# A change to a kernel

A Trainium2 kernel in raw Bass. Each change is traced through the code before it is run; then its result is given, and at the end why.

## The inputs

From the reference program:

~~~python
D_MODEL = 1024
BATCH = 1
SEQ = 512
DEPTH = 4
DEC_BATCH = 1
DEC_SEQ = 32
PAST_LEN = 256
CHUNK = 64
EPS = 1e-6
NEG_INF = -1e30
MIXER_PATTERN = ('gla', 'band_attn', 'rglru')
GLA_HEADS = 4
GLA_DK = D_MODEL // 2 // GLA_HEADS
GLA_DV = D_MODEL // GLA_HEADS
GLA_GATE_RANK = 16
GLA_GATE_TAU = 16.0
GLA_IN = 2 * GLA_HEADS * GLA_DK + 2 * GLA_HEADS * GLA_DV
ATT_HEADS = 16
ATT_DH = D_MODEL // ATT_HEADS
ATT_PREV_CHUNKS = 8
ATT_BAND = ATT_PREV_CHUNKS * CHUNK
ATT_MAX_REL = 128
LRU_WIDTH = ((4 * D_MODEL // 3 + 255) // 256) * 256
LRU_BLOCKS = 16
LRU_BLOCK = LRU_WIDTH // LRU_BLOCKS
CONV_WIDTH = 4
LRU_C = 8.0
D_FF = ((8 * D_MODEL // 3 + 255) // 256) * 256
kernel_name = 'hybrid_streaming_encoder_step'
~~~

The reference program's inputs, by name, type and shape:

~~~text
x_prompt: float32 [1, 512, 1024]
x_sample: float32 [1, 32, 1024]
state_l0_gla: float32 [1, 4, 128, 256]
cache_l1_k: float32 [1, 256, 16, 64]
cache_l1_v: float32 [1, 256, 16, 64]
state_l2_h: float32 [1, 1536]
state_l2_conv: float32 [1, 3, 1536]
state_l3_gla: float32 [1, 4, 128, 256]
l0_norm_mix: float32 [1024]
l0_gla_w_in: float32 [1024, 3072]
l0_gla_w_gate_a: float32 [1024, 16]
l0_gla_w_gate_b: float32 [16, 512]
l0_gla_b_gate: float32 [512]
l0_gla_head_norm: float32 [256]
l0_gla_w_out: float32 [1024, 1024]
l0_norm_ffn: float32 [1024]
l0_ffn_w_in: float32 [1024, 5632]
l0_ffn_w_out: float32 [2816, 1024]
l1_norm_mix: float32 [1024]
l1_att_w_qkv: float32 [1024, 3072]
l1_att_rel_bias: float32 [16, 257]
l1_att_w_out: float32 [1024, 1024]
l1_norm_ffn: float32 [1024]
l1_ffn_w_in: float32 [1024, 5632]
l1_ffn_w_out: float32 [2816, 1024]
l2_norm_mix: float32 [1024]
l2_lru_w_in: float32 [1024, 3072]
l2_lru_conv_w: float32 [4, 1536]
l2_lru_conv_b: float32 [1536]
l2_lru_w_rgate: float32 [16, 96, 96]
l2_lru_b_rgate: float32 [1536]
l2_lru_w_igate: float32 [16, 96, 96]
l2_lru_b_igate: float32 [1536]
l2_lru_lambda: float32 [1536]
l2_lru_w_out: float32 [1536, 1024]
l2_norm_ffn: float32 [1024]
l2_ffn_w_in: float32 [1024, 5632]
l2_ffn_w_out: float32 [2816, 1024]
l3_norm_mix: float32 [1024]
l3_gla_w_in: float32 [1024, 3072]
l3_gla_w_gate_a: float32 [1024, 16]
l3_gla_w_gate_b: float32 [16, 512]
l3_gla_b_gate: float32 [512]
l3_gla_head_norm: float32 [256]
l3_gla_w_out: float32 [1024, 1024]
l3_norm_ffn: float32 [1024]
l3_ffn_w_in: float32 [1024, 5632]
l3_ffn_w_out: float32 [2816, 1024]
final_norm: float32 [1024]
~~~

## The kernel

This version passes the check below. Parts that the changes do not touch are left out, as marked.

~~~python
from contextlib import ExitStack
import concourse.bass as bass
from concourse import mybir
F32 = mybir.dt.float32
F32R = mybir.dt.float32r
U32 = mybir.dt.uint32
ALU = mybir.AluOpType
ACT = mybir.ActivationFunctionType
AX = mybir.AxisListType
ds = bass.ds
P = 128
D_MODEL, SEQ, DEC_SEQ, PAST = 1024, 512, 32, 256
TOK = SEQ + DEC_SEQ
HALF = TOK // 2
XT = D_MODEL // P
EPS = 1e-6
NEG_INF = -1e30
GLA_HEADS, GLA_DK, GLA_DV, GATE_RANK, GATE_TAU = 4, 128, 256, 16, 16.0
CHUNK = 64
NCHUNK = SEQ // CHUNK
QT = SEQ // P
VT = GLA_DV // P
ATT_HEADS, ATT_DH, MAX_REL = 16, 64, 128
PAIRS = ATT_HEADS // 2
REL = 2 * MAX_REL + 1
BT_ROW = SEQ + P
CT = PAST // P
# ... lines 28 to 35 stand in the diff
NGROUP = LT // GT
CPAD = CONV_W - 1
# ... lines 38 to 42 left out
CH = CW // 2
# ... lines 44 to 54 left out
FT = D_FF // P
FH = FT // 2
KMAX = 12
# ... lines 58 to 65 left out
    at, out = 0, {}
# ... lines 67 to 73 left out
MIXERS = ["gla", "att", "lru", "gla"]
MIX_BLOCKS = {"gla": 1 + 6 * GLA_HEADS, "att": 3 * PAIRS, "lru": 2 * LT}
MIX_OUT_K = {"gla": XT, "att": XT, "lru": LT}
# ... lines 77 to 83 stand in the diff
    return base, at
def encoder_step(nc, d, o, layers=4):
    base, total_blocks = schedule(layers)
    stat_of, n_stat = {}, 0
# ... lines 88 to 94 left out
    last = layers - 1
    ctx = ExitStack()
    with ctx:
        def sb(name, shape, dt=F32, c=ctx):
            return c.enter_context(nc.sbuf_tensor(name, shape, dt))
        def sem(name):
            return ctx.enter_context(nc.semaphore(name))
# ... lines 102 to 105 left out
        w_hi = [sb(f"w_hi{s}", [P, KMAX, P], F32R) for s in range(2)]
        w_lo = [sb(f"w_lo{s}", [P, KMAX, P], F32R) for s in range(2)]
        ident = sb("ident", [P, P])
        mean_x = sb("mean_x", [P, 1])
        mean_h = sb("mean_h", [P, P])
        eps = sb("eps", [P, 1])
# ... lines 112 to 116 left out
        rms5 = sb("rms5", [P, QT + 1])
        row_sq = sb("row_sq", [P, QT + 1])
        inv5 = sb("inv5", [P, QT + 1])
        rstd = sb("rstd", [P, TOK])
# ... lines 121 to 137 left out
        def make_gla(a):
# ... lines 139 to 145 left out
            b.update(low=a("gla_low", [2 * GATE_RANK, TOK]), wb=a("gla_wb", [2 * GATE_RANK, GLA_HEADS * GLA_DK]),
# ... lines 147 to 149 left out
                     y_hi=a("gla_y_hi", [P, XT, TOK], F32R))
# ... lines 151 to 166 left out
        def make_lru(a):
            b = {n: a("lru_" + n, [P, GT, CW]) for n in ("xc", "r", "i", "t", "a")}
            b.update(gate=a("lru_gate", [P, GT, TOK]), xp=[a(f"lru_xp{c}", [P, CW + CPAD + 1]) for c in range(2)],
                     gate_w=a("lru_gate_w", [P, 2, len(GATE_LIST), P]),
                     tail=a("lru_tail", [P, 8, LT]), y_hi=a("lru_y_hi", [P, LT, TOK], F32R))
            with ExitStack() as c:
                b["h"] = sb("lru_h", [P, LT, TOK], F32, c)
            b["y_lo"] = a("lru_y_lo", [P, LT, TOK], F32R)
# ... lines 175 to 181 stand in the diff
        aux = [ctx.enter_context(nc.psum_tensor(f"aux{i}", [P, 2, 512], F32)) for i in range(2)]
        A0, A1, A2, A3 = (aux[i // 2][:, i % 2, :] for i in range(4))
        def halves(ap):
            return ap.rearrange("p (a n) -> p a n", a=2)
        def one(t, m, cols=slice(0, TOK), rows=slice(0, P)):
            return t[rows, ds(m, 1), cols].rearrange("p a n -> p (a n)")
        bias_dram = nc.dram_tensor("bias_scratch", (ATT_HEADS, BT_ROW), F32).ap()
        s_vec, s_rel, s_bs = sem("vec_rows_in"), sem("rel_in"), sem("bias_stored")
        s_xr, s_g0 = [sem(f"x_rows_in{t}") for t in range(QT + 1)], sem("first_gain_in")
        s_wz, s_xs, s_x0a, s_rsq = sem("warm_zero"), sem("x_sample"), sem("x_start_act"), sem("row_squares")
# ... lines 192 to 194 left out
        s_hi, s_lo, s_mm, s_free = sem("w_hi"), sem("w_lo"), sem("block_done"), sem("block_read")
        s_xt, s_x0, s_xhi, s_xlo = sem("x_turned"), sem("x_start"), sem("xg_hi"), sem("xg_lo")
        s_xsq, s_xad, s_sq = sem("x_square"), sem("square_added"), sem("squares_summed")
        s_st1, s_rms, s_inv, s_st2, s_rstd = (sem(n) for n in ("mean_mm", "rms", "inv_rms", "inv_spread", "inv_ready"))
        s_sg, s_h, s_hhi, s_hlo = sem("ffn_silu"), sem("ffn_h"), sem("h_hi"), sem("h_lo")
        s_wb, s_gm, s_z, s_abs, s_exp, s_ln, s_mn, s_g, s_b, s_e, s_df, s_ekd = (sem("gla_" + n) for n in (
            "gate_b_in", "gate_mm", "z", "abs", "exp", "ln", "min", "g", "cumsum", "exps", "diff", "exp_kd"))
        s_qe, s_ke, s_kd, s_vtm, s_vte, s_kdm, s_kde, s_atm, s_ate, s_um, s_s, s_om, s_oe, s_sil = (sem("gla_" + n) for n in (
            "qe", "ke", "kd", "v_turned", "v_rows", "kd_turned", "kd_rows", "scores", "masked", "outer", "state",
            "o_mm", "o_read", "silu"))
        s_asm = sem("gla_sample_scores")
        s_at0, s_sin, s_sout, s_hst, s_hrt, s_hn, s_on, s_yv, s_yhi, s_ylo = (sem("gla_" + n) for n in (
            "at_zero", "state_in", "state_out", "head_mean", "head_rms", "head_inv", "o_normed", "y", "y_hi", "y_lo"))
        s_bt = [sem(f"att_bias_in{c}") for c in range(2)]
        s_kc = [sem(f"att_cache_in{c}") for c in range(2)]
        s_btm, s_tm, s_te, s_kvo, s_sm, s_sc, s_p, s_iv, s_pn, s_ptm, s_pte, s_pvm, s_ahi, s_alo = (
# ... lines 211 to 227 stand in the diff
        def heads_at(n):
            return [(h, n - GLA_STEPS * h) for h in range(GLA_HEADS) if 0 <= n - GLA_STEPS * h < 3 * GLA_STEPS]
        def due(n, first, every):
# ... lines 231 to 243 left out
        def gain(name, m):
            return vec_a[:, ds(m + COL_A[name], 1)]
        def norm_after(i, what):
            if what == "mix_out":
                return f"l{i}_norm_ffn"
            return f"l{i + 1}_norm_mix" if i < last else "final_norm"
        def norm_no(i, name):
            if name == "mix_out":
                return stat_of[i, "ffn"]
            return stat_of[i + 1, "mix"] if i < last else stat_of["final"]
        def next_k(i, name):
            n = ORDER.index(name) + 1
            if n < len(ORDER):
                return {"mix_out": MIX_OUT_K[MIXERS[i]], "up0": XT, "down0": FH, "up1": XT, "down1": FH}[ORDER[n]]
            if i == last:
                return None
            return "low" if MIXERS[i + 1] == "gla" else XT
        def split_tiles(i, name):
            return XT * (1 + 2 * i + (name == "down1"))
        X_BANKS = [slot[m // 2][:, m % 2, :] for m in range(4)] + [A0, A1, A2, A3]
# ... lines 264 to 266 left out
        def _(sp):
# ... lines 268 to 278 left out
            def load(b, par, src, kt):
                if not (isinstance(b, int) and b < 2):
                    sp.wait_ge(s_lo, b - 1)
                sp.dma_start(raw[par][:, 0:kt, :], src).then_inc(s_raw[par], 16)
# ... lines 283 to 297 left out
            for i in range(layers):
# ... lines 299 to 331 left out
                elif kind == "att":
                    w = w3(pre + "att_w_qkv")
                    wo_att = w3(pre + "att_w_out")
                    def load_pair(j):
# ... lines 336 to 339 left out
                        for dst, name in ((AT["kc"], "cache_l1_k"), (AT["vc"], "cache_l1_v")):
                            src = d[name].rearrange("a (c p) h e -> (a p) c (h e)", p=P)
                            sp.dma_start(dst[j % 2][:, :, :], src[:, :, j * P:(j + 1) * P]).then_inc(s_kc[j % 2], 16)
                    def store_kv(j):
                        sp.wait_ge(s_te, 3 * j + 3)
                        for n, src in ((4, AT["k_t"]), (5, AT["v_t"])):
                            dst = o[n].rearrange("a (t p) h e -> (a p) t (h e)", p=P)
                            sp.dma_start(dst[:, :, j * P:(j + 1) * P], src[:, 0:QT, :]).then_inc(s_kvo, 16)
                            dst = o[n + 2].rearrange("a t h e -> (a t) (h e)")
                            sp.dma_start(dst[:, j * P:(j + 1) * P], src[0:DEC_SEQ, QT, :]).then_inc(s_kvo, 16)
                    def load_part(n):
# ... lines 351 to 359 stand in the diff
                    sp.wait_ge(s_bs, 16)
# ... lines 361 to 367 stand in the diff
                        if n % 3 == 1 and 1 <= n // 3 - 1 <= PAIRS:
                            store_kv(n // 3 - 2)
# ... lines 370 to 380 left out
                b0, kt = base[i, "mix_out"], MIX_OUT_K[kind]
# ... lines 382 to 385 left out
                if kind == "lru":
                    sp.wait_ge(s_tlr, 1)
                    for n, r0, r1 in ((9, 0, 3), (11, 3, 6), (8, 6, 7), (10, 7, 8)):
                        dst = (o[n][0] if r1 <= 6 else o[n]).rearrange("c (n p) -> (c n) p", p=P)
                        sp.dma_start(dst, LR["tail_rows"][r0 * LT:r1 * LT, :]).then_inc(s_tlo, 16)
                wi, wo = w3(pre + "ffn_w_in"), w3(pre + "ffn_w_out")
                for hf in range(2):
                    b0 = base[i, f"up{hf}"]
                    with sp.Fori(0, FH) as t:
                        for j in range(2):
                            load(b0 + t * 2 + j, (b0 + j) % 2, wi[:, :, ds(t * P + (j * D_FF + hf * FH * P), P)], XT)
                    b0 = base[i, f"down{hf}"]
                    with sp.Fori(0, XT // 2) as m2:
# ... lines 399 to 412 stand in the diff
            act.dma_start(raw[0][:, 0, :].rearrange("p (k n) -> p k n", k=XT), w3("l0_gla_w_gate_a")).then_inc(s_raw[0], 16)
            def split(b, par, kt):
                if kt is None:
                    return
                act.wait_ge(s_raw[par], (b - par) * 8 + 16)
                if not (isinstance(b, int) and b < 2):
                    act.wait_ge(s_mm, b - 1)
                if kt == "low":
                    act.activation(w_hi[par][:, 0:XT, 0:GATE_RANK], raw[par][:, 0, :].rearrange("p (k n) -> p k n", k=XT),
                                   ACT.Copy).then_inc(s_hi, 1)
                else:
                    act.activation(w_hi[par][:, 0:kt, :], raw[par][:, 0:kt, :], ACT.Copy).then_inc(s_hi, 1)
            def xg_split(m, norm):
                act.activation(one(xg_hi, m), one(x, m), ACT.Copy, scale=gain(norm, m)).then_inc(s_xhi, 1)
            def x_square(k, m, par, first=False):
# ... lines 428 to 439 left out
            def stat(k):
                act.wait_ge(s_st1, k)
                act.activation(rms5[:, :], A2[:, 480:481 + QT], ACT.Sqrt, bias=eps[:, 0:1]).then_inc(s_rms, 1)
# ... lines 443 to 573 left out
            def attention(i, b0):
# ... lines 575 to 625 left out
                def step(j, n):
                    if j >= 2 and n < 8:
                        pair_step(j - 2, PAIR_STEPS + n)
                    pair_step(j - 1, n)
                split(b0 + 1, (b0 + 1) % 2, XT)
                stat(stat_of[i, "mix"])
                split(b0 + 2, b0 % 2, XT)
                split(b0 + 3, (b0 + 1) % 2, XT)
                for j in range(1, PAIRS):
# ... lines 635 to 646 stand in the diff
                    act.wait_ge(s_free, b0 + lru_x(n) + 1)
                    act.wait_ge(s_cst, n + 1)
# ... lines 649 to 706 left out
                def step(n):
                    for g, m in groups_at(n):
                        group_step(g, m)
# ... lines 710 to 719 left out
                for n in range(XT * LRU_BLOCKS, XT * LRU_BLOCKS + LRU_PERIOD):
                    if n == XT * LRU_BLOCKS + 1:
                        split(b, b % 2, LT)
# ... lines 723 to 728 stand in the diff
                def two(m2, nxt, ahead=False):
                    for j in range(2):
                        if j or not ahead:
                            split(b0 + m2 * 2 + (j + 1), (p0 + j + 1) % 2, nxt if j else kt)
                        if norm:
                            act.wait_ge(s_free, b0 + m2 * 2 + (j + 1))
# ... lines 735 to 741 stand in the diff
                        two(m2, kt)
                else:
                    with act.Fori(1, XT // 2 - 1) as m2:
                        two(m2, kt)
# ... lines 746 to 752 stand in the diff
                        split(b0 + t * 2 + 1, 1 - b0 % 2, XT)
                        if first and hf == 0:
                            stat(stat_of[i, "ffn"])
                        act.wait_ge(s_free, b0 + t * 2 + 1)
                        act.activation(FF["sg"][:, :], FF["g"][:, :], ACT.Silu).then_inc(s_sg, 1)
                        split(b0 + t * 2 + 2, b0 % 2, nxt)
                        act.wait_ge(s_h, t + (q0 + 1))
                        act.activation(one(FF["h_hi"], t), FF["u"][:, :], ACT.Copy).then_inc(s_hhi, 1)
                    up(0, True, XT)
                    with act.Fori(1, FH - 1) as t:
                        up(t, False, XT)
# ... lines 764 to 775 stand in the diff
            dve.memset(w_lo[1][:, 0:4, :].bitcast(F32), 0.0).then_inc(s_wz, 1)
            dve.memset(mean_x[:, :], 1.0 / D_MODEL)
# ... lines 778 to 782 left out
            dve.memset(eps[:, :], EPS).then_inc(s_cd, 1)
            def split(b, par, kt):
                if kt is None:
                    return
                dve.wait_ge(s_hi, b + 1)
                if kt == "low":
                    dve.tensor_tensor(w_hi[par][:, 0:XT, GATE_RANK:2 * GATE_RANK],
                                      raw[par][:, 0, :].rearrange("p (k n) -> p k n", k=XT),
                                      w_hi[par][:, 0:XT, 0:GATE_RANK].bitcast(F32), ALU.subtract).then_inc(s_lo, 1)
                else:
                    dve.tensor_tensor(w_lo[par][:, 0:kt, :], raw[par][:, 0:kt, :], w_hi[par][:, 0:kt, :].bitcast(F32),
                                      ALU.subtract).then_inc(s_lo, 1)
            def last_square(k):
                dve.wait_ge(s_xsq, XT * k)
                dve.wait_ge(s_xad, (XT - 2) * k)
                dve.tensor_tensor(sq_sum[:, :], sq_sum[:, :], sq_x[(XT - 1) % 2][:, :], ALU.add).then_inc(s_sq, 1)
            def xg_split(m, norm, u):
                dve.wait_ge(s_xhi, u + 1)
                dve.scalar_tensor_tensor(one(xg_lo, m), one(x, m), gain(norm, m), one(xg_hi, m).bitcast(F32),
                                         ALU.mult, ALU.subtract).then_inc(s_xlo, 1)
# ... lines 803 to 806 left out
            def stat(k, dst):
                dve.wait_ge(s_rms, k + 1)
                dve.reciprocal(inv5[:, :], rms5[:, :]).then_inc(s_inv, 1)
                dve.wait_ge(s_st2, k + 1)
                dve.tensor_copy(dst[:, 0:SEQ], A3[:, :])
                dve.tensor_copy(dst[:, SEQ:TOK], A2[:, 0:DEC_SEQ]).then_inc(s_rstd, 1)
                dve.wait_ge(s_rstd, k + 1)
# ... lines 814 to 844 left out
                def step(ins):
                    nonlocal done
                    done += 1
                    ins.then_inc(s_lst, 1)
                    dve.wait_ge(s_lst, done)
# ... lines 850 to 954 left out
                    dve.tensor_tensor(GL["y_lo"][:, m, :], GL["yv"][:, :], GL["y_hi"][:, m, :].bitcast(F32),
                                      ALU.subtract).then_inc(s_ylo, 1)
# ... lines 957 to 999 left out
            def attention(i, b0):
                def take(n):
                    b, (j, part) = b0 + n, (n // 3, n % 3)
                    dst = AT[("q", "k", "v")[part]][j % 2]
                    if j >= 2:
                        dve.wait_ge(s_sm, (j - 1) * 2 * ITEMS)
                        dve.wait_ge(s_tm, (j - 1) * 3)
                    if part:
                        read(b, b % 2, dst[:, :])
                    else:
                        dve.wait_ge(s_mm, b + 1)
                        dve.scalar_tensor_tensor(halves(dst[:, ::-1]), slot[b % 2][:, :, 0:HALF], -ATT_DH ** -0.5,
                                                 halves(rstd[:, :]), ALU.mult, ALU.mult).then_inc(s_free, 1)
# ... lines 1013 to 1035 left out
                    dve.tensor_tensor(AT["y_lo"][:, j, 0:SEQ], A2[:, :], AT["y_hi"][:, j, 0:SEQ].bitcast(F32), ALU.subtract)
                    dve.tensor_tensor(AT["y_lo"][:, j, SEQ:TOK], A3[:, 0:DEC_SEQ],
                                      AT["y_hi"][:, j, SEQ:TOK].bitcast(F32), ALU.subtract).then_inc(s_alo, 1)
# ... lines 1039 to 1045 left out
                def step(j, n):
                    if j >= 2 and n < 8:
                        pair_step(j - 2, PAIR_STEPS + n)
                    pair_step(j - 1, n)
# ... lines 1050 to 1055 left out
                for j in range(1, PAIRS):
                    for n in range(PAIR_STEPS):
                        if n % XT == 0:
# ... lines 1059 to 1071 stand in the diff
                    if part == 0:
                        read(b0 + b, (b0 + b) % 2, LR["gate"][:, n % GT, :])
                        return
                    ps, xp, cut = slot[(b0 + b) % 2], LR["xp"][n % 2], SEQ - HALF
                    dve.wait_ge(s_mm, b0 + b + 1)
# ... lines 1077 to 1090 left out
                def rest(n):
# ... lines 1092 to 1113 left out
                    dve.tensor_tensor(LR["y_lo"][:, n, :], LR["gate"][:, n % GT, :], LR["y_hi"][:, n, :].bitcast(F32),
                                      ALU.subtract).then_inc(s_lylo, 1)
# ... lines 1116 to 1132 left out
                def step(n):
                    for g, m in groups_at(n):
                        group_step(g, m)
# ... lines 1136 to 1149 left out
                take(LRU_BLOCKS - 1)
                b = b0 + LRU_BLOCKS + 1
                for n in range(XT * LRU_BLOCKS, XT * LRU_BLOCKS + LRU_PERIOD):
# ... lines 1153 to 1158 stand in the diff
                def two(m2, nxt, ahead=False):
                    for j in range(2):
# ... lines 1161 to 1163 left out
                        dve.wait_ge(s_mm, b + 1)
                        dve.tensor_tensor(halves(one(x, m)), slot[(p0 + j) % 2][:, :, 0:HALF], halves(one(x, m)),
                                          ALU.add).then_inc(s_free, 1)
                        if norm and isinstance(m, int) and m == XT - 1:
# ... lines 1168 to 1174 stand in the diff
                    two(m2, kt)
# ... lines 1176 to 1182 stand in the diff
                        b, p0 = b0 + t * 2, b0 % 2
                        split(b + 1, 1 - p0, XT)
# ... lines 1185 to 1189 left out
                        dve.wait_ge(s_free, b + 2)
                        dve.wait_ge(s_sg, t + (q0 + 1))
                        dve.tensor_tensor(FF["u"][:, :], FF["sg"][:, :], FF["u"][:, :], ALU.mult).then_inc(s_h, 1)
                        dve.wait_ge(s_hhi, t + (q0 + 1))
                        dve.tensor_tensor(one(FF["h_lo"], t), FF["u"][:, :], one(FF["h_hi"], t).bitcast(F32),
                                          ALU.subtract).then_inc(s_hlo, 1)
                    up(0, True, XT)
                    with dve.Fori(1, FH - 1) as t:
                        up(t, False, XT)
# ... lines 1199 to 1230 stand in the diff
            pe.wait_ge(s_xr[QT], 16)
            for m in range(XT):
# ... lines 1233 to 1248 left out
            def k_step(par, k, kt, hi, lo):
                for w, a, at in ((w_hi, hi, 0), (w_hi, lo, 1), (w_lo, hi, 2)):
                    for hf in range(2):
                        ins = pe.matmul(slot[par][:, hf, 0:HALF], w[par][:, k, :], a[:, k, hf * HALF:(hf + 1) * HALF],
                                        start=(k == 0 and at == 0), stop=(k == kt - 1 and at == 2))
                return ins
# ... lines 1255 to 1261 left out
            def mm_block(b, par, kt, hi, lo, ready=None, hooks={}, between=None, low=False):
# ... lines 1263 to 1275 left out
            def stat_sum(k, mean):
                pe.wait_ge(s_sq, k)
                for t in range(QT + 1):
                    cols = slice(t * P, (t + 1) * P) if t < QT else slice(TOK - P, TOK)
                    ins = pe.matmul(A2[:, 480 + t:481 + t], sq_sum[:, cols], mean[:, 0:1], start=True, stop=True)
                ins.then_inc(s_st1, 1)
            def stat_spread(k):
                pe.wait_ge(s_inv, k + 1)
# ... lines 1284 to 1292 stand in the diff
                mm_block(b0, p0, XT, xg_hi, xg_lo, ready=(s_xlo, lambda n: seen + n + 1), hooks=hooks, low=low)
                if k == 0:
# ... lines 1295 to 1297 left out
            def gla(i, b0):
# ... lines 1299 to 1402 left out
                    def step(k):
                        for h, n in heads_at((b - 1) * XT + k):
                            head_step(h, n)
# ... lines 1406 to 1409 left out
            def attention(i, b0):
# ... lines 1411 to 1487 left out
                def step(j, n):
                    if j >= 2 and n < 8:
                        pair_step(j - 2, PAIR_STEPS + n)
                    pair_step(j - 1, n)
                def part(n, between=None):
                    mm_block(b0 + n, (b0 + n) % 2, XT, xg_hi, xg_lo, between=between)
                first_two(i, b0, stat_of[i, "mix"], XT * 2 * i)
# ... lines 1495 to 1517 stand in the diff
                    pe.wait_ge(s_tap, (CONV_W - 1) * (GT * g + (2 if t == 0 else 3)))
                    if m >= 2 or g:
# ... lines 1520 to 1522 left out
                    if g == 0:
                        pe.wait_ge(s_rstd, stat_of[i, "mix"] + 1)
                    side = [k for k, _ in GATE_TILES[t] if k != t]
                    for hf in range(2):
                        cols = slice(hf * CH, (hf + 1) * CH)
# ... lines 1528 to 1534 left out
                def step(n):
                    for g, rel in groups_at(n):
                        for m, at in enumerate(gate_slots(g)):
                            if rel == at:
                                gate(g, m)
                first_two(i, b0, stat_of[i, "mix"], XT * 2 * i)
                for n in range(2, LRU_BLOCKS):
                    mm_block(b0 + n, (b0 + n) % 2, XT, xg_hi, xg_lo, between=lambda k: step(n * XT + k))
                def tail():
                    pe.wait_ge(s_htail, LT)
# ... lines 1545 to 1550 stand in the diff
                    mm_block(b0, p0, kt, hi, lo, ready=ready)
                    if tail:
                        tail()
                    mm_block(b0 + 1, 1 - p0, kt, hi, lo)
                with pe.Fori(1, XT // 2) as m2:
# ... lines 1556 to 1563 stand in the diff
                        first_two(i, b0, stat_of[i, "ffn"], XT * (2 * i + 1))
                    with pe.Fori(1 if hf == 0 else 0, FH) as t:
# ... lines 1566 to 1585 stand in the diff
            pool.memset(ST["tri_f"][:, :], 1.0).then_inc(s_p0, 1)
            pool.memset(ST["bias_rows"][:, :], -1.0).then_inc(s_p0, 1)
# ... lines 1588 to 1605 left out
            def x_norm_sum(k, stored=()):
                def add(m, par):
# ... lines 1608 to 1641 left out
            def attention(i, b0):
                pool.wait_ge(s_sq, stat_of[i, "mix"])
                for j in range(PAIRS):
                    pool.wait_ge(s_bt[j % 2], (j // 2 + 1) * 16)
                    pool.memset(AT["bias"][j % 2][CHUNK:P, :, SEQ - CHUNK:SEQ], -NEG_INF).then_inc(s_btm, 1)
                return ((s_kvo, 64 * PAIRS),)
# ... lines 1648 to 1659 left out
                    pool.tensor_copy(LR["tail"][:, 0:3, n], xp[:, SEQ:SEQ + CPAD])
                    pool.tensor_copy(LR["tail"][:, 3:6, n], xp[:, CS + DEC_SEQ:CS + DEC_SEQ + CPAD]).then_inc(s_tail, 1)
# ... lines 1662 to 1668 left out
                    pool.tensor_copy(LR["tail"][:, 6, n:n + 1], LR["h"][:, n, SEQ - 1:SEQ])
                    pool.tensor_copy(LR["tail"][:, 7, n:n + 1], LR["h"][:, n, TOK - 1:TOK]).then_inc(s_htail, 1)
# ... lines 1671 to 1710 left out
~~~

## The check

Each version is built for the chip and then run in the instruction-level simulator with its race detector on. The run must end, and the outputs must be finite and agree with the reference within bounds. A version can fail by a data race, a semaphore race, a deadlock, NaN or inf, wrong values, a read of memory that it has not written, or a refusal by the build. The simulator fills memory that was never written with NaN and refuses most reads of bytes that still belong to an earlier tile. The race detector takes semaphore waits and drains, with what follows from them, as order. Queue order serves between TensorE's matmuls and transposes, except in the row-tile case below; on another engine it does not order a compute instruction's write after an earlier compute instruction's read, whatever the distance. It also counts as data races, when nothing orders them, two engines on one PSUM bank and 32-partition quadrant, reads included; two matmuls from different row tiles of one tiling mode into one bank and quadrant; and two Pool instructions in which different Q7 cores both read or both write the same 16 partitions, the cores being counted from each operand's start partition. A wait on an engine's compute instruction covers its earlier compute instructions. Most reads of SBUF or PSUM bytes last written under another tensor's name are refused, padding included.

## Change 1, to the kernel above

~~~diff
--- before.py
+++ after.py
@@ -28,8 +28,10 @@
 ITEMS = QT + 1
 ALL, SAMPLE = slice(0, P), slice(P - DEC_SEQ, P)
 PAIR_STEPS = 3 * XT
+WARM_UP = 23
 SUM_AT, SPREAD_AT = 6, 2
-AHEAD = XT - 1
+EARLY = 5
+ATT_OUT = [XT - 1] * EARLY + [EARLY] + [XT] * (XT - EARLY)
 LRU_W, LRU_BLK, CONV_W, LRU_C = 1536, 96, 4, 8.0
 LT = LRU_W // P
 GT = 3
@@ -77,7 +79,7 @@
 def schedule(layers):
     at, base = 0, {}
     for i in range(layers):
-        for name, n in (("mix_in", MIX_BLOCKS[MIXERS[i]]), ("mix_out", XT),
+        for name, n in (("mix_in", MIX_BLOCKS[MIXERS[i]]), ("mix_out", XT if MIXERS[i] != "att" else len(ATT_OUT)),
                         ("up0", 2 * FH), ("down0", XT), ("up1", 2 * FH), ("down1", XT)):
             base[i, name] = at
             at += n
@@ -175,7 +177,8 @@
             b["tail_rows"] = b["a"][0:8 * LT, 0, 0:P]
             return b
         def make_end(a):
-            return dict(y=a("end_y", [P, XT, TOK]), rows=a("end_rows", [P, QT + 1, D_MODEL]))
+            a("end_behind_ffn", [P, 2 * FH * TOK + 3 * TOK])
+            return dict(xf=[a(f"end_xf{c}", [P, TOK]) for c in range(2)], rows=a("end_rows", [P, QT + 1, D_MODEL]))
         ST, FF, GL, AT, LR, EN = (with_region(m) for m in
                                   (make_start, make_ffn, make_gla, make_att, make_lru, make_end))
         slot = [ctx.enter_context(nc.psum_tensor(f"slot{s}", [P, 2, 512], F32)) for s in range(2)]
@@ -211,17 +214,20 @@
             sem("att_" + n) for n in ("bias_masked", "turned", "turned_read", "kv_out", "score_mm",
                                       "score", "prob", "inv_sum", "prob_normed", "prob_turned", "prob_read",
                                       "pv_mm", "y_hi", "y_lo"))
+        s_last, s_lastx = sem("att_last_pair_mm"), sem("att_last_pair_added")
         s_pad, s_gw0, s_gin, s_gelu, s_cst, s_c0, s_tap, s_tail, s_gmm, s_gsg, s_th, s_ta, s_w, s_sqr, s_ix, s_u, s_scan, s_htail = (
             sem("lru_" + n) for n in ("pad", "gate_zero", "gate_in", "gelu", "conv_state", "conv0", "taps", "x_tail",
                                       "gate_mm", "sigmoid", "tanh", "exps", "w", "sqrt", "ix", "u", "scan", "h_tail"))
         s_lyv, s_lyhi, s_lylo, s_tlm, s_tlr, s_tlo, s_le, s_l = (sem("lru_" + n) for n in (
             "y", "y_hi", "y_lo", "tail_turned", "tail_rows", "tail_out", "lam_exp", "lam"))
-        s_yc, s_ym, s_ye0, s_ye1, s_yo, s_lab = (sem(n) for n in ("y_cols", "y_turned", "y_rows_lo", "y_rows_hi", "y_out", "lam_abs"))
+        s_xf, s_ym, s_ye, s_yd, s_ya, s_yo, s_lab = (sem(n) for n in (
+            "end_x_gain", "end_turned", "end_rows", "end_scaled_dve", "end_scaled_act", "y_out", "lam_abs"))
         s_go, s_lst, s_p0, s_tri, s_hp = (sem(n) for n in ("go_ones", "lam_steps", "pool_consts", "tri", "head_square"))
         def one3(t, n, a, b, parts=slice(0, P)):
             return t[parts, ds(n, 1), a:b].rearrange("p a n -> p (a n)")
         ORDER = ["mix_in", "mix_out", "up0", "down0", "up1", "down1"]
-        END_BANKS = ((A0, A1), (slot[0][:, 0, :], slot[0][:, 1, :]))
+        END_BANKS = ((A3, A2), (A0, A1))
+        END_HALVES = (slice(0, D_MODEL // 2), slice(D_MODEL // 2, D_MODEL))
         SCORE_BANK = (A0, A1)
         def item(t):
             return (ALL, (t + 1) * P) if t < QT else (SAMPLE, PAST + DEC_SEQ)
@@ -351,9 +357,13 @@
                         if n < 3 * PAIRS:
                             at = n // 3 * P + n % 3 * D_MODEL
                             load(b0 + n, (b0 + n) % 2, w[:, :, at:at + P], XT)
+                        elif n == 3 * PAIRS + EARLY:
+                            load(b0 + n, (b0 + n) % 2,
+                                 wo_att[:, XT - 1, 0:EARLY * P].rearrange("p (m n) -> p m n", n=P), EARLY)
                         else:
-                            at = (n - 3 * PAIRS) * P
-                            load(b0 + n, (b0 + n) % 2, wo_att[:, :, at:at + P], XT)
+                            m = n - 3 * PAIRS
+                            at, kt = ((m - 1) if m > EARLY else m) * P, ATT_OUT[m]
+                            load(b0 + n, (b0 + n) % 2, wo_att[:, 0:kt, at:at + P], kt)
                     for n in range(3):
                         load_part(n)
                     sp.wait_ge(s_mm, b0 + 1)
@@ -361,7 +371,7 @@
                     load_pair(0)
                     load_part(3)
                     load_pair(1)
-                    for n in range(4, 3 * PAIRS + XT):
+                    for n in range(4, 3 * PAIRS + len(ATT_OUT)):
                         load_part(n)
                         if n % 3 == 0 and 2 <= n // 3 - 1 < PAIRS:
                             load_pair(n // 3 - 1)
@@ -399,14 +409,15 @@
                         for j in range(2):
                             load(b0 + m2 * 2 + j, (b0 + j) % 2,
                                  wo[:, hf * FH:(hf + 1) * FH, ds(m2 * (2 * P) + j * P, P)], FH)
-            for t in range(QT + 1):
-                sp.wait_ge(s_ye0, t + 1)
-                sp.wait_ge(s_ye1, t + 1)
-                if t < QT:
-                    sp.dma_start(o[0][0, t * P:(t + 1) * P, :], EN["rows"][:, t, :]).then_inc(s_yo, 16)
-                else:
-                    sp.dma_start(o[1][0], EN["rows"][0:DEC_SEQ, t, :]).then_inc(s_yo, 16)
-            sp.wait_ge(s_yo, 16 * (QT + 1))
+            y_rows = o[0].rearrange("a (t p) n -> (a p) t n", p=P)
+            for h, cols in enumerate(END_HALVES):
+                sp.wait_ge(s_yd, 3 * (h + 1))
+                sp.dma_start(y_rows[:, 0:3, cols], EN["rows"][:, 0:3, cols]).then_inc(s_yo, 16)
+                sp.wait_ge(s_ya, h + 1)
+                sp.dma_start(y_rows[:, 3:4, cols], EN["rows"][:, 3:4, cols]).then_inc(s_yo, 16)
+            sp.wait_ge(s_ya, 3)
+            sp.dma_start(o[1][0], EN["rows"][SAMPLE, QT, :]).then_inc(s_yo, 16)
+            sp.wait_ge(s_yo, 16 * 5)
         @block.scalar
         def _(act):
             act.dma_start(ST["gain_rows"][P - DEC_SEQ:P - DEC_SEQ + XT, :], d["l0_norm_mix"].rearrange("(c p) -> c p", p=P)).then_inc(s_g0, 16)
@@ -635,12 +646,33 @@
                     for n in range(PAIR_STEPS):
                         if n % XT == 1:
                             b = b0 + 3 * j + n // XT + 1
-                            split(b, b % 2, XT)
+                            split(b, b % 2, XT if b < b0 + 3 * PAIRS else ATT_OUT[0])
                         step(j, n)
-                b = b0 + 3 * PAIRS + 1
-                split(b, b % 2, XT)
-                for n in range(PAIR_STEPS + 8):
+                for n in range(EARLY * (XT - 1)):
+                    if n % (XT - 1) == 1:
+                        split_out(i, b0, n // (XT - 1) + 1)
                     step(PAIRS, n)
+                out = b0 + 3 * PAIRS
+                split_out(i, b0, EARLY + 1)
+                for m in range(EARLY):
+                    if m < EARLY - 1:
+                        act.wait_ge(s_lastx, m + 1)
+                    else:
+                        act.wait_ge(s_free, out + EARLY + 1)
+                    x_done(i, m)
+                    if m == 1:
+                        split_out(i, b0, EARLY + 2)
+                for m in range(EARLY, XT):
+                    if m > EARLY:
+                        split_out(i, b0, m + 2)
+                    act.wait_ge(s_free, out + m + 2)
+                    x_done(i, m)
+            def split_out(i, b0, n):
+                b = b0 + 3 * PAIRS + n
+                split(b, b % 2, ATT_OUT[n] if n < len(ATT_OUT) else next_k(i, "mix_out"))
+            def x_done(i, m):
+                x_square(norm_no(i, "mix_out"), m, m % 2, first=(m == 0))
+                xg_split(m, norm_after(i, "mix_out"))
             def lru(i, b0):
                 def conv0(n):
                     g, j = divmod(n, GT)
@@ -723,6 +755,23 @@
                     step(n)
                 act.wait_ge(s_tlm, 1)
                 act.activation(LR["tail_rows"], A0[0:8 * LT, 0:P], ACT.Copy).then_inc(s_tlr, 1)
+            def end_rows(m):
+                main, rest = END_BANKS[m % 2]
+                act.wait_ge(s_ym, m + 1)
+                act.activation(EN["rows"][:, 0:QT, m * P:(m + 1) * P], main.rearrange("p (t n) -> p t n", n=P), ACT.Copy)
+                act.activation(EN["rows"][SAMPLE, QT, m * P:(m + 1) * P], rest[SAMPLE, 0:P], ACT.Copy).then_inc(s_ye, 1)
+            def last_project(i, b0, kt):
+                act.activation(rms5[:, 0:1], eps[:, 0:1], ACT.Sqrt)
+                for m in range(XT):
+                    if m < XT - 1:
+                        split(b0 + m + 1, (b0 + m + 1) % 2, kt)
+                    if m:
+                        end_rows(m - 1)
+                    act.wait_ge(s_free, b0 + m + 1)
+                    x_square(stat_of["final"], m, m % 2, first=(m == 0))
+                    if m >= 2:
+                        act.wait_ge(s_ym, m - 1)
+                    act.activation(EN["xf"][m % 2][:, :], one(x, m), ACT.Copy, scale=gain("final_norm", m)).then_inc(s_xf, 1)
             def project_out(i, name, b0, kt):
                 p0 = b0 % 2
                 norm = None if name == "down0" else norm_after(i, name)
@@ -735,7 +784,7 @@
                             x_square(norm_no(i, name), m2 * 2 + j, j, first=(isinstance(m2, int) and m2 + j == 0))
                         if norm and norm != "final_norm":
                             xg_split(m2 * 2 + j, norm)
-                ahead = name == "mix_out" and MIXERS[i] in ("att", "lru")
+                ahead = name == "mix_out" and MIXERS[i] == "lru"
                 two(0, kt, ahead)
                 if norm and norm_no(i, name) == 1:
                     for m2 in range(1, XT // 2 - 1):
@@ -746,7 +795,8 @@
                 two(XT // 2 - 1, next_k(i, name))
             for i in range(layers):
                 {"gla": gla, "att": attention, "lru": lru}[MIXERS[i]](i, base[i, "mix_in"])
-                project_out(i, "mix_out", base[i, "mix_out"], MIX_OUT_K[MIXERS[i]])
+                if MIXERS[i] != "att":
+                    project_out(i, "mix_out", base[i, "mix_out"], MIX_OUT_K[MIXERS[i]])
                 for hf in range(2):
                     b0, q0 = base[i, f"up{hf}"], (2 * i + hf) * FH
                     def up(t, first, nxt):
@@ -764,12 +814,17 @@
                     up(FH - 1, False, FH)
                     if i == 0 and hf == 0:
                         decay_abs()
-                    project_out(i, f"down{hf}", base[i, f"down{hf}"], FH)
+                    if i == last and hf == 1:
+                        last_project(i, base[i, "down1"], FH)
+                    else:
+                        project_out(i, f"down{hf}", base[i, f"down{hf}"], FH)
             stat(stat_of["final"])
-            for t in range(QT + 1):
-                rows = P if t < QT else DEC_SEQ
-                act.wait_ge(s_ym, 2 * t + 1)
-                act.activation(EN["rows"][0:rows, t, 0:512], END_BANKS[t % 2][0][0:rows, :], ACT.Copy).then_inc(s_ye0, 1)
+            end_rows(XT - 1)
+            act.wait_ge(s_inv, stat_of["final"] + 1)
+            for h, cols in enumerate(END_HALVES):
+                act.activation(EN["rows"][:, 3, cols], EN["rows"][:, 3, cols], ACT.Copy, scale=inv5[:, 3:4]).then_inc(s_ya, 1)
+            act.activation(EN["rows"][SAMPLE, QT, :], EN["rows"][SAMPLE, QT, :], ACT.Copy,
+                           scale=inv5[SAMPLE, QT:QT + 1]).then_inc(s_ya, 1)
         @block.vector
         def _(dve):
             dve.memset(w_lo[0][:, 0, :].bitcast(F32), 0.0)
@@ -1059,13 +1114,49 @@
                             take(3 * j + n // XT - 1)
                         if n % XT == 2:
                             b = b0 + 3 * j + n // XT + 1
-                            split(b, b % 2, XT)
+                            split(b, b % 2, XT if b < b0 + 3 * PAIRS else ATT_OUT[0])
                         step(j, n)
-                take(3 * PAIRS - 1)
-                b = b0 + 3 * PAIRS + 1
-                split(b, b % 2, XT)
-                for n in range(PAIR_STEPS + 8):
+                for n in range(EARLY * (XT - 1)):
+                    b, k = n // (XT - 1), n % (XT - 1)
+                    if k == 0 and b == 0:
+                        take(3 * PAIRS - 1)
+                    elif k == 0:
+                        add_out(b0, b - 1, b - 1)
+                    if k == 2:
+                        split_out(i, b0, b + 1)
                     step(PAIRS, n)
+                add_out(b0, EARLY - 1, EARLY - 1)
+                split_out(i, b0, EARLY + 1)
+                out = b0 + 3 * PAIRS
+                for m in range(EARLY):
+                    if m < EARLY - 1:
+                        dve.wait_ge(s_last, m + 1)
+                    else:
+                        dve.wait_ge(s_mm, out + EARLY + 1)
+                    dve.tensor_tensor(halves(one(x, m)), slot[(out + EARLY + m) % 2][:, :, 0:HALF], halves(one(x, m)),
+                                      ALU.add).then_inc(s_lastx if m < EARLY - 1 else s_free, 1)
+                    if m == 3:
+                        x_done(i, 0)
+                x_done(i, 1)
+                split_out(i, b0, EARLY + 2)
+                for m in range(2, EARLY):
+                    x_done(i, m)
+                for m in range(EARLY, XT):
+                    if m > EARLY:
+                        split_out(i, b0, m + 2)
+                    add_out(b0, m + 1, m)
+                    x_done(i, m)
+            def add_out(b0, n, m):
+                b = b0 + 3 * PAIRS + n
+                dve.wait_ge(s_mm, b + 1)
+                dve.tensor_tensor(halves(one(x, m)), slot[b % 2][:, :, 0:HALF], halves(one(x, m)), ALU.add).then_inc(s_free, 1)
+            def split_out(i, b0, n):
+                b = b0 + 3 * PAIRS + n
+                split(b, b % 2, ATT_OUT[n] if n < len(ATT_OUT) else next_k(i, "mix_out"))
+            def x_done(i, m):
+                if m == XT - 1:
+                    last_square(norm_no(i, "mix_out"))
+                xg_split(m, norm_after(i, "mix_out"), m + split_tiles(i, "mix_out"))
             def lru(i, b0):
                 def take(b):
                     part, n = LRU_ORDER[b]
@@ -1153,6 +1244,14 @@
                     if n == XT * LRU_BLOCKS + 7:
                         split(b, b % 2, LT)
                     step(n)
+            def last_project(i, b0, kt):
+                for m in range(XT):
+                    if m < XT - 1:
+                        split(b0 + m + 1, (b0 + m + 1) % 2, kt)
+                    dve.wait_ge(s_mm, b0 + m + 1)
+                    dve.tensor_tensor(halves(one(x, m)), slot[(b0 + m) % 2][:, :, 0:HALF], halves(one(x, m)),
+                                      ALU.add).then_inc(s_free, 1)
+                last_square(stat_of["final"])
             def project_out(i, name, b0, kt):
                 p0 = b0 % 2
                 norm = None if name == "down0" else norm_after(i, name)
@@ -1168,7 +1267,7 @@
                             last_square(norm_no(i, name))
                         if norm and norm != "final_norm":
                             xg_split(m, norm, m + split_tiles(i, name))
-                ahead = name == "mix_out" and MIXERS[i] in ("att", "lru")
+                ahead = name == "mix_out" and MIXERS[i] == "lru"
                 if ahead:
                     two(0, kt, True)
                 with dve.Fori(1 if ahead else 0, XT // 2 - 1) as m2:
@@ -1176,7 +1275,8 @@
                 two(XT // 2 - 1, next_k(i, name))
             for i in range(layers):
                 {"gla": gla, "att": attention, "lru": lru}[MIXERS[i]](i, base[i, "mix_in"])
-                project_out(i, "mix_out", base[i, "mix_out"], MIX_OUT_K[MIXERS[i]])
+                if MIXERS[i] != "att":
+                    project_out(i, "mix_out", base[i, "mix_out"], MIX_OUT_K[MIXERS[i]])
                 for hf in range(2):
                     b0, q0 = base[i, f"up{hf}"], (2 * i + hf) * FH
                     def up(t, first, nxt):
@@ -1199,32 +1299,31 @@
                     up(FH - 1, False, FH)
                     if i == 0 and hf == 0:
                         decays_of_lru()
-                    project_out(i, f"down{hf}", base[i, f"down{hf}"], FH)
-            stat(stat_of["final"], rstd)
-            for m in range(XT):
-                dve.scalar_tensor_tensor(EN["y"][:, m, :], x[:, m, :], gain("final_norm", m), rstd[:, :],
-                                         ALU.mult, ALU.mult).then_inc(s_yc, 1)
-            for t in range(QT + 1):
-                rows = P if t < QT else DEC_SEQ
-                dve.wait_ge(s_ym, 2 * t + 2)
-                dve.tensor_copy(EN["rows"][0:rows, t, 512:1024], END_BANKS[t % 2][1][0:rows, :]).then_inc(s_ye1, 1)
+                    if i == last and hf == 1:
+                        last_project(i, base[i, "down1"], FH)
+                    else:
+                        project_out(i, f"down{hf}", base[i, f"down{hf}"], FH)
+            dve.wait_ge(s_rms, stat_of["final"] + 1)
+            dve.reciprocal(inv5[:, :], rms5[:, :]).then_inc(s_inv, 1)
+            dve.wait_ge(s_inv, stat_of["final"] + 1)
+            for h, cols in enumerate(END_HALVES):
+                dve.wait_ge(s_ye, (h + 1) * (XT // 2))
+                for t in range(3):
+                    dve.tensor_scalar(EN["rows"][:, t, cols], EN["rows"][:, t, cols], inv5[:, t:t + 1], None,
+                                      ALU.mult).then_inc(s_yd, 1)
         @block.tensor
         def _(pe):
             def turn(out, in_, at=0):
                 rows = slice(at, at + in_.shape[0])
                 return pe.transpose(out, in_, ident[rows, rows])
             pe.wait_ge(s_wz, 1)
-            for n in range(8):
-                pe.matmul(X_BANKS[n % 4][:, 0:HALF], w_lo[0][:, 0, :], w_lo[1][:, 0:4, :].rearrange("p k n -> p (k n)")[:, 0:HALF],
-                          start=True, stop=True)
-            for n in range(8):
-                pe.matmul(X_BANKS[n % 4], w_lo[0][:, 0, :], w_lo[1][:, 0:4, :].rearrange("p k n -> p (k n)"), start=True, stop=True)
-            for n in range(8):
-                pe.matmul(X_BANKS[4 + n // 4][32 * (n % 4):32 * (n % 4) + 32, :], w_lo[0][:, 0, 0:32].bitcast(F32),
-                          w_lo[1][:, 0:4, :].rearrange("p k n -> p (k n)").bitcast(F32), start=True, stop=True)
+            zeros = w_lo[1][:, 0:4, :].rearrange("p k n -> p (k n)")
+            for n in range(WARM_UP):
+                pe.matmul(X_BANKS[n % 4][:, 0:HALF], w_lo[0][:, 0, :], zeros[:, 0:HALF], start=True, stop=True)
             for n in range(6):
-                pe.matmul(X_BANKS[n % 4][:, 0:HALF], w_lo[0][:, 0, :], w_lo[1][:, 0:4, :].rearrange("p k n -> p (k n)")[:, 0:HALF],
-                          start=True, stop=True)
+                pe.matmul(X_BANKS[n % 4], w_lo[0][:, 0, :], zeros, start=True, stop=True)
+            for n in range(4):
+                pe.matmul(X_BANKS[n % 4][:, 0:P], w_lo[0][:, 0, :], zeros[:, 0:P], start=True, stop=True)
             pe.wait_ge(s_cp, 1)
             pe.wait_ge(s_g0, 16)
             turn(A3[:, XT * DEC_SEQ:XT * DEC_SEQ + XT], ST["gain_rows"][P - DEC_SEQ:P - DEC_SEQ + XT, :], P - DEC_SEQ)
@@ -1284,9 +1383,8 @@
                 if k == 0:
                     pe.wait_ge(s_vc, 4)
                 for t in range(QT):
-                    pe.matmul(A3[:, t * P:(t + 1) * P], inv5[:, t:t + 1].broadcast_to([P, P]), ident[:, :], start=True, stop=True)
-                pe.matmul(A2[:, 0:DEC_SEQ], inv5[SAMPLE, QT:QT + 1].broadcast_to([DEC_SEQ, P]),
-                          ident[SAMPLE, SAMPLE], start=True, stop=True).then_inc(s_st2, 1)
+                    turn(A3[:, t * P:(t + 1) * P], inv5[:, t:t + 1].broadcast_to([P, P]))
+                turn(A2[:, 0:DEC_SEQ], inv5[SAMPLE, QT:QT + 1].broadcast_to([DEC_SEQ, P]), P - DEC_SEQ).then_inc(s_st2, 1)
             def first_two(i, b0, k, seen, low=False):
                 p0 = b0 % 2
                 hooks = {SUM_AT: lambda: stat_sum(k, mean_x)} if k else {}
@@ -1495,23 +1593,37 @@
                 part(2)
                 for n in range(3, 3 * PAIRS):
                     part(n, lambda k: step(n // 3, n % 3 * XT + k))
-                b = b0 + 3 * PAIRS
-                for m in range(2):
-                    pe.wait_ge(s_lo, b + m + 1)
-                    pe.wait_ge(s_free, b + m - 1)
-                for k in range(AHEAD):
-                    pe.wait_ge(s_alo, k + 1)
-                    for m in range(2):
-                        k_step((b + m) % 2, k, XT, AT["y_hi"], AT["y_lo"])
-                        step(PAIRS, 2 * k + m)
-                for n in range(2 * AHEAD, PAIR_STEPS + 8):
-                    step(PAIRS, n)
-                pe.wait_ge(s_alo, XT)
-                for m in range(2):
-                    for k in range(AHEAD, XT):
-                        ins = k_step((b + m) % 2, k, XT, AT["y_hi"], AT["y_lo"])
-                    ins.then_inc(s_mm, 1)
-                return AT["y_hi"], AT["y_lo"], None
+                out = b0 + 3 * PAIRS
+                for n, kt in enumerate(ATT_OUT):
+                    b = out + n
+                    pe.wait_ge(s_lo, b + 1)
+                    pe.wait_ge(s_free, b - 1)
+                    if n == EARLY:
+                        pe.wait_ge(s_alo, XT)
+                        for m in range(EARLY):
+                            if m == 1:
+                                pe.wait_ge(s_free, b)
+                            if m >= 2:
+                                pe.wait_ge(s_lastx, m - 1)
+                            ins = last_pair((b + m) % 2, b % 2, m)
+                            ins.then_inc(s_last if m < EARLY - 1 else s_mm, 1)
+                        continue
+                    if n == EARLY + 1:
+                        pe.wait_ge(s_lastx, EARLY - 1)
+                    for k in range(kt):
+                        if n == 0:
+                            pe.wait_ge(s_alo, k + 1)
+                        ins = k_step(b % 2, k, kt, AT["y_hi"], AT["y_lo"])
+                        if k == kt - 1:
+                            ins.then_inc(s_mm, 1)
+                        if n < EARLY:
+                            step(PAIRS, n * (XT - 1) + k)
+            def last_pair(par, wp, m):
+                for w, a, n in ((w_hi, AT["y_hi"], 0), (w_hi, AT["y_lo"], 1), (w_lo, AT["y_hi"], 2)):
+                    for hf in range(2):
+                        ins = pe.matmul(slot[par][:, hf, 0:HALF], w[wp][:, m, :], a[:, XT - 1, hf * HALF:(hf + 1) * HALF],
+                                        start=(n == 0), stop=(n == 2))
+                return ins
             def lru(i, b0):
                 def gate(g, m):
                     t, w = m // 2, m % 2
@@ -1545,6 +1657,19 @@
                     pe.wait_ge(s_tail, LT)
                     turn(A0[0:8 * LT, 0:P], LR["tail"][:, :, :].rearrange("p c n -> p (c n)")).then_inc(s_tlm, 1)
                 return LR["y_hi"], LR["y_lo"], (s_lylo, lambda n: n + 1), tail
+            def end_turn(m):
+                main, rest = END_BANKS[m % 2]
+                pe.wait_ge(s_xf, m + 1)
+                if m >= 2:
+                    pe.wait_ge(s_ye, m - 1)
+                for t in range(QT):
+                    turn(main[:, t * P:(t + 1) * P], EN["xf"][m % 2][:, t * P:(t + 1) * P])
+                turn(rest[:, 0:P], EN["xf"][m % 2][:, TOK - P:TOK]).then_inc(s_ym, 1)
+            def last_project(b0, q0):
+                for m in range(XT):
+                    mm_block(b0 + m, (b0 + m) % 2, FH, FF["h_hi"], FF["h_lo"],
+                             ready=(s_hlo, lambda n: q0 + n + 1) if m == 0 else None,
+                             between=lambda k: end_turn(m - 1) if m and k == 7 else None)
             def project_out(b0, kt, hi, lo, ready, tail=None):
                 p0 = b0 % 2
                 if ready:
@@ -1556,8 +1681,11 @@
                     mm_block(b0 + m2 * 2, p0, kt, hi, lo)
                     mm_block(b0 + m2 * 2 + 1, 1 - p0, kt, hi, lo)
             for i in range(layers):
-                hi, lo, ready, *tail = {"gla": gla, "att": attention, "lru": lru}[MIXERS[i]](i, base[i, "mix_in"])
-                project_out(base[i, "mix_out"], MIX_OUT_K[MIXERS[i]], hi, lo, ready, *tail)
+                if MIXERS[i] == "att":
+                    attention(i, base[i, "mix_in"])
+                else:
+                    hi, lo, ready, *tail = {"gla": gla, "lru": lru}[MIXERS[i]](i, base[i, "mix_in"])
+                    project_out(base[i, "mix_out"], MIX_OUT_K[MIXERS[i]], hi, lo, ready, *tail)
                 for hf in range(2):
                     b0 = base[i, f"up{hf}"]
                     if hf == 0:
@@ -1566,20 +1694,13 @@
                         mm_block(b0 + t * 2, b0 % 2, XT, xg_hi, xg_lo)
                         mm_block(b0 + t * 2 + 1, 1 - b0 % 2, XT, xg_hi, xg_lo)
                     q0 = (2 * i + hf) * FH
-                    project_out(base[i, f"down{hf}"], FH, FF["h_hi"], FF["h_lo"], (s_hlo, lambda n: q0 + n + 1))
+                    if i == last and hf == 1:
+                        last_project(base[i, "down1"], q0)
+                    else:
+                        project_out(base[i, f"down{hf}"], FH, FF["h_hi"], FF["h_lo"], (s_hlo, lambda n: q0 + n + 1))
+            pe.wait_ge(s_ye, XT - 1)
             stat_sum(stat_of["final"], mean_x)
-            stat_spread(stat_of["final"])
-            pe.wait_ge(s_yc, XT)
-            pe.wait_ge(s_free, total_blocks)
-            for t in range(QT + 1):
-                rows, cols = (P, slice(t * P, (t + 1) * P)) if t < QT else (DEC_SEQ, slice(SEQ, TOK))
-                if t >= 2:
-                    pe.wait_ge(s_ye0, t - 1)
-                    pe.wait_ge(s_ye1, t - 1)
-                for half in range(2):
-                    for c in range(4):
-                        ins = turn(END_BANKS[t % 2][half][0:rows, c * P:(c + 1) * P], EN["y"][:, 4 * half + c, cols])
-                    ins.then_inc(s_ym, 1)
+            end_turn(XT - 1)
         @block.gpsimd
         def _(pool):
             pool.memset(ident[:, :], 0.0).then_inc(s_p0, 1)
~~~

### Trace

1. The hunks, in order.
 - Constants: `WARM_UP = 23`, `EARLY = 5`, `ATT_OUT = [7]*5 + [5] + [8]*3`; `AHEAD` goes.
 - `schedule`: the attention `mix_out` takes 9 blocks.
 - `make_end`: a spacer over the FFN area, `xf[2]`, `rows`.
 - Semaphores: `s_last`, `s_lastx`, `s_xf`, `s_ye`, `s_yd`, `s_ya`. `END_BANKS = ((A3, A2), (A0, A1))`.
 - SP: the loads of block 24+5, and five output DMAs.
 - ACT and DVE: attention tail, `last_project`, end scaling.
 - PE: warm-up, `turn` in `stat_spread`, the attention tail, `last_pair`, `end_turn`, `last_project`.

2. Block counting. With out = b0+24, blocks out+0..4 hold tiles m=0..4 over k=0..6. Block out+5 holds k=7 for m=0..4. Blocks out+6..8 hold m=5..7 over all 8 k. SP uses `(m - 1) if m > EARLY`, so n=30 loads column tile 5 and n=32 loads tile 7. The special source `wo_att[:, XT - 1, 0:EARLY * P]` becomes [128,5,128], which matches `raw[:, 0:5, :]`. In block out+5, `s_mm` rises once (m=4) and `s_free` once (m=4), so one increment per block holds.

3. Does the odd count break parities? The layer bases were 0, 93, 185, 277 and become 0, 93, 186, 278. The printed code takes `b % 2`, `(b0 + j) % 2` and `1 - b0 % 2`. GLA at an even base is layer 0's case. LRU becomes even for the first time; its printed lines use `slot[(b0 + b) % 2]`, and the rest is left out. Raw counts `(b - par) * 8 + 16` hold for either parity.

4. PSUM slots in block out+5, with b=out+5.
 - m=0 writes slot b%2 after `s_free >= b-1` = out+4, so out+3 has been read.
 - m=1 waits `s_free >= b`, so out+4 has been read.
 - m=2, 3, 4 wait `s_lastx` 1, 2, 3, which are the reads of m=0, 1, 2.
 - Block out+6 uses the slot of m=3 and waits `s_lastx` 4. Block out+7 waits `s_free` out+6, set by the read of m=4.
 Every reuse is covered.

5. `x[m]` is updated twice by DVE. Is the second read ordered after the first write? The Trainium skill's Vector page says that queue order alone does not make such a read safe. The last adds of m=0..3 wait `s_last`, and PE had waited `s_free >= out+4`. The add of m=4 waits `s_mm >= out+6`, after PE's wait for `s_free >= out+5`. Both chains cover the earlier add.

6. Splits in the tail. ACT at n=1, 8, 15, 22, 29 splits out+1..5; then 6, 7 (after m=1), 8 and 9. Block out+9 is `up0`'s first, with kt=8. DVE does the same at k==2, then 6, 7, 8, 9. Each `w_hi` rewrite waits `s_mm >= b-1`, the last user of that parity. `last_pair` reads `w_hi[b % 2]` throughout, and split out+7 waits `s_mm` out+6, set only by m=4.

7. Is there a cycle? ACT `x_done(0)` needs `s_lastx` 1; DVE calls `x_done(0)` after its m=3 add, with ACT already able to go. ACT's split of out+7 needs PE m=4, which needs `s_lastx` 3, and that add precedes DVE's `x_done(0)`. DVE's m=4 add needs only `s_mm`. DVE's split out+7 follows ACT's. No cycle here.

8. Attention steps against block out+0. PE waits `s_alo >= k+1` before `step(PAIRS, k)`. At k=6 it needs pair 6's `y_lo` with only steps 0..5 issued; the old loop had issued 0..11. DVE has steps 0..6 before `add_out` of block 0. If pair 6's last product fell in PE step 30 or 31, PE would stop for ever. The body of `pair_step` is left out, as are its cases for n=32..34. This stays open. Pair 7 is safe: 35 steps exceed the old 32 before `s_alo >= 8`.

9. `store_kv(7)` sits after the load of n=28 (out+4), so PE's blocks through out+4 do not depend on it. The `load_pair` conditions add none.

10. Norm work. `x_square(…, m, m % 2)` runs m=0..7 once each; `last_square` comes at m=7. `s_xlo` rises in tile order. ACT reads `x[m]` after `s_lastx` m+1 or `s_free`, which are the final values. The counts match `XT * (2 * i + 1)` in the FFN's first block.

11. Warm-up. `zeros` is the [128,512] region memset with `s_wz`, and `w_lo[0]` was set earlier on DVE. A0 and A1 are no longer zeroed. `X_BANKS[m]` for m=4..7 are A0..A3 and receive the turned x, though those lines are partly left out. Operands are all float32r.

12. `stat_spread`. `turn` of a broadcast [128,128] column gives out[p,n] = inv5[n], the old product. The sample turn has `at` = 96, so `ident[96:128, 96:128]` with a [128,32] output. Source and output are both fp32, and a transpose needs one dtype for the two.

13. End region. `D_FF` = 2816, FH = 11. The spacer is 25·544 = 13,600 floats, the size of h_hi, h_lo and three [P,544] tiles. With xf (1,088) and rows (5,120) the total is 19,808 floats. LRU's y_hi and h or y_lo take 13,056, before five [P,3,CW] tiles, the gates and weights; the region probably does not grow. The spacer keeps `xf` and `rows` off `FF["h_hi"]` and `h_lo`, still read in down1.

14. Pipelining in `last_project`.
 - Trip m=0: ACT splits b0+1, waits `s_free` b0+1, squares and writes xf[0] (`s_xf` 1).
 - Trip m=1: PE at k==7 of block 1 turns tile 0 into A3/A2; ACT's `end_rows(0)` takes `s_ym` 1.
 - Trip m=4: `end_turn(3)` waits `s_xf` 4 and `s_ye` 2; ACT's xf[0] rewrite waits `s_ym` 3, so tile 2 has been turned.
 - Last: `end_turn(6)` in block 7, then `s_ye` 7, `stat_sum` into A2 after ACT read tile 6 from it, then `end_turn(7)` into A0/A1 with `s_ye` 6.
 ACT's `stat` reads A2 while PE writes A0/A1: different banks.

15. Layout. `turn(rest[:, 0:P], xf[:, 416:544])` puts tokens 512..543 on partitions 96..127, and ACT reads `rest[SAMPLE, 0:P]`. `stat_sum`'s column 4 covers the same tokens, so `inv5[SAMPLE, 4]` matches. x times gain, turned, then times 1/rms per row is the same norm.

16. DVE scaling. h=0 waits `s_ye` 4 (columns 0..511), h=1 waits 8. `inv5` is waited on through `s_inv`. SP waits `s_yd` 3 and 6, `s_ya` 1, 2, 3, then `s_yo` 80 for five DMAs.

17. ACT scaling. Is `rows[:, 3, 512:]`, written partly by ACT's own `end_rows(XT - 1)`, ordered before the scale? `s_inv` follows from `s_rms`, issued before `end_rows(7)`, so it covers tiles 0..6 only. No ACT wait covers `s_ye` 8. Between the first copy of tile 7 and the h=1 scale stand the sample copy and the h=0 scale; between the sample copy and its scale stand two activations. These are write-then-read and write-then-write pairs on one engine at a distance. The stated detector rule denies queue order to a write after an earlier read, which this is not. The Vector page found one intervening op enough on DVE; for ScalarE at this distance the Trainium skill does not say. A residual race risk.

18. The early `rms5[:, 0:1]` write: DVE's last read of `rms5` lies before many `s_free` increments ACT has waited on. The later `stat` write follows PE's wait on `s_ye` 7. Ordered.

19. Weighing. The printed waits close slot reuse, x updates, the xf double buffer and the bank handover. Two points stay open: the hidden steps against `s_alo >= 7` (a deadlock if late) and the same-engine pairs of step 17 (a race if the detector wants a semaphore). Neither is shown to fail. The riskiest new access that closes is `stat_sum`'s write to A2, by `pe.wait_ge(s_ye, XT - 1)`. The forecast is a pass, with a data race as the next likelier result.

Verdict before the run: it passes the check (chance of passing: 69 in 100).

### Result

The version failed with a data race.

~~~text
RaceCondition: Single-core race (core 0)
READ(end_rows) without proper synchronization with prior op WRITE(end_rows) which is Activation instruction #1277, but this READ is only synchronized with Activation instructions through #1276.
Prior Instruction I-3911 : ACT Activation wait:S[end_turned]>=8 out=[dt.float32@end_rows_set+896:[[5120, 128], [1024, 4], [1, 128]]] in=[dt.float32@aux0_set:[[1024, 128], [1, 512]], 0, 1, 0] func=ActivationFunctionType.Copy 
Current Instruction I-3915 : ACT Activation out=[dt.float32@end_rows_set+3584:[[5120, 128], [1, 512]]] in=[dt.float32@end_rows_set+3584:[[5120, 128], [1, 512]], 0, dt.float32@inv5_set+3:[[5, 128], [1, 1]], 0] func=ActivationFunctionType.Copy  update:S[end_scaled_act]++1
~~~

## Trying a fix

Step 17 named this pair: #1277 (`end_rows+896`, tile 7) is the main copy in `end_rows(XT - 1)`, and I-3915 (`+3584`, 3 * 1024 + 512) is the h=1 scale. A repair can have ACT wait `s_ye` 8, which also covers the sample pair.

~~~diff
--- before.py
+++ after.py
@@ -821,4 +821,5 @@
             stat(stat_of["final"])
             end_rows(XT - 1)
+            act.wait_ge(s_ye, XT)
             act.wait_ge(s_inv, stat_of["final"] + 1)
             for h, cols in enumerate(END_HALVES):
~~~

The sample copy of tile 7 raises `s_ye` to 8, and a wait on it covers the main copy before it, so both remaining scales are ordered. The count is reached by ACT's own earlier instruction, so no cycle arises, and no space is used. What the race could still hide is little: the sample scale, DVE's second half, the last output DMAs and the value comparison. A pass is likely. Chance of passing: 91 in 100.

The patched version passed the check.

The run confirms that with ACT waiting for its eighth `s_ye` the check finds no race and the values agree; the patched version was not run on a chip. It is a cure: the semaphore is raised when the sample copy completes. The h=0 scale needs only tiles 0..3, so it gives up its freedom to start before tile 7's copies complete.

## Why change 1 failed

The check decides the case: waits and drains give order, and among compute instructions queue order serves only between TensorE's matmuls and transposes, except in the row-tile case, so an ACT compute instruction's read after an earlier one's write needs a wait or a drain that reaches the write. Before the change, ACT wrote columns 0:512 of `EN["rows"]` once and only the output DMA, behind its waits, read them.

Chip harm is unclear. The Vector page measured stale same-engine reads between consecutive ops, a ScalarE case included; here two activations intervene.

The trace in hindsight. Step 17 had the pair and the right reach of `s_inv` ("covers tiles 0..6 only"), then went wrong: "The stated detector rule denies queue order to a write after an earlier read, which this is not." That took one clause as the whole rule. An ACT read after an ACT write falls under no exception, so with no wait reaching tile 7's copy the race was certain. Step 17 weighed distance instead, for which its evidence, one intervening op being enough, was measured on DVE.

Step 19 then wrote "Neither is shown to fail" and forecast a pass; the facts in step 17 already showed the failure.

Step 8's possible deadlock over `s_alo` is not there: the patched version keeps those lines and ran to the end in the simulator.

To carry over. When a change makes an engine other than TensorE read bytes that it wrote itself, as in an in-place rescale, find a wait or a drain that reaches the last write of those bytes; a wait whose chain starts before that write does not, and instructions in between do not count as order for the checker.
